# A change to a kernel

A Trainium2 kernel in raw Bass. Each change is traced through the code before it is run; then its result is given, and at the end why.

## The inputs

From the reference program:

~~~python
D_MODEL = 1024
BATCH = 1
SEQ = 256
DEPTH = 2
HEAD_DIM = 64
ATT_WIDTH = D_MODEL // 2
ATT_HEADS = ATT_WIDTH // HEAD_DIM
SG_WIDTH = D_MODEL // 4
SG_GROUPS = 4
SG_GROUP_DIM = SG_WIDTH // SG_GROUPS
CONV_WIDTH = D_MODEL // 4
MIX_WIDTH = ATT_WIDTH + SG_WIDTH + CONV_WIDTH
Q_OFF = 0
K_OFF = Q_OFF + ATT_WIDTH
V_OFF = K_OFF + ATT_WIDTH
SGU_OFF = V_OFF + ATT_WIDTH
SGV_OFF = SGU_OFF + SG_WIDTH
CA_OFF = SGV_OFF + SG_WIDTH
CG_OFF = CA_OFF + CONV_WIDTH
IN_COLS = CG_OFF + CONV_WIDTH
MOBA_BLOCK = 256
MOBA_TOPK = 3
Q_CHUNK = 128
SG_CHUNK = 128
CONV_TAPS = 31
ROPE_THETA = 10000.0
N_EXPERTS = 16
N_EXPERT_GROUPS = 4
EXPERTS_PER_GROUP = N_EXPERTS // N_EXPERT_GROUPS
TOP_K = 2
D_EXPERT = D_MODEL // 2
LN_EPS = 1e-5
NEG = -1e30
DEEPNORM_ALPHA = (2.0 * DEPTH) ** 0.25
DEEPNORM_BETA = (8.0 * DEPTH) ** -0.25
kernel_name = "hymba_moba_gmlp_conformer_grouped_moe"
_drawn_inputs = setup_inputs
def setup_inputs(seed: int = 0) -> dict:
    key = jax.random.key(seed)
    ks = jax.random.split(key, 24)
    f32 = jnp.float32
    nrm = lambda k, shape, sc: jax.random.normal(k, shape, f32) * sc
    gain = lambda k, shape: 1.0 + 0.02 * jax.random.normal(k, shape, f32)
    return {
        "x": jax.random.normal(ks[0], (BATCH, SEQ, D_MODEL), f32),
        "ln_in_g": gain(ks[1], (D_MODEL,)),
        "ln_in_b": nrm(ks[2], (D_MODEL,), 0.02),
        "w_in": nrm(ks[3], (DEPTH, D_MODEL, IN_COLS), D_MODEL ** -0.5),
        "w_out": nrm(ks[4], (DEPTH, MIX_WIDTH, D_MODEL), MIX_WIDTH ** -0.5 * DEEPNORM_BETA),
        "sg_ln_g": gain(ks[5], (DEPTH, SG_WIDTH)),
        "sg_ln_b": nrm(ks[6], (DEPTH, SG_WIDTH), 0.02),
        "sg_w": nrm(ks[7], (DEPTH, SG_GROUPS, SG_CHUNK, SG_CHUNK), SG_CHUNK ** -0.5),
        "sg_b": gain(ks[8], (DEPTH, SG_GROUPS, SG_CHUNK)),
        "conv_w": nrm(ks[9], (DEPTH, CONV_TAPS, CONV_WIDTH), CONV_TAPS ** -0.5),
        "conv_b": nrm(ks[10], (DEPTH, CONV_WIDTH), 0.02),
        "conv_ln_g": gain(ks[11], (DEPTH, CONV_WIDTH)),
        "conv_ln_b": nrm(ks[12], (DEPTH, CONV_WIDTH), 0.02),
        "ln_mix_g": gain(ks[13], (DEPTH, D_MODEL)),
        "ln_mix_b": nrm(ks[14], (DEPTH, D_MODEL), 0.02),
        "w_router": nrm(ks[15], (D_MODEL, N_EXPERTS), D_MODEL ** -0.5),
        "router_bias": nrm(ks[16], (N_EXPERTS,), 0.01),
        "w_gate": nrm(ks[17], (DEPTH, N_EXPERTS, D_MODEL, D_EXPERT), D_MODEL ** -0.5),
        "w_up": nrm(ks[18], (DEPTH, N_EXPERTS, D_MODEL, D_EXPERT), D_MODEL ** -0.5),
        "w_down": nrm(ks[19], (DEPTH, N_EXPERTS, D_EXPERT, D_MODEL), D_EXPERT ** -0.5 * DEEPNORM_BETA),
        "ln_ffn_g": gain(ks[20], (DEPTH, D_MODEL)),
        "ln_ffn_b": nrm(ks[21], (DEPTH, D_MODEL), 0.02),
    }
def setup_inputs(seed=0):
    import zlib
    import numpy as np
    out = dict(_drawn_inputs(seed))
    spreads = {}
    factors = {'sg_ln_g': 14.596,
     'sg_ln_b': 17.202,
     'sg_b': 4.627,
     'conv_b': 3.012,
     'conv_ln_g': 4.413,
     'conv_ln_b': 8.0}
    for name, (base, spread) in spreads.items():
        noise = np.random.default_rng([zlib.crc32(name.encode()), seed]).standard_normal(out[name].shape)
        drawn = base * np.exp(spread * noise) if base else spread * noise
        out[name] = __import__('jax').numpy.asarray(drawn.astype(out[name].dtype))
    for name, factor in factors.items():
        out[name] = (out[name] * factor).astype(out[name].dtype)
    return out
~~~

## The kernel

This version passes the check below. Parts that the changes do not touch are left out, as marked.

~~~python
import math
from contextlib import ExitStack
import numpy as np
import concourse.bass as bass
from concourse import mybir
ALU = mybir.AluOpType
ACT = mybir.ActivationFunctionType
AX_X = mybir.AxisListType.X
AX_XY = mybir.AxisListType.XY
F32 = mybir.dt.float32
BF16 = mybir.dt.bfloat16
I32 = mybir.dt.int32
F32R = mybir.dt.float32r
P = 128
SEQ = 256
TB = SEQ // P
D = 1024
KC = D // P
DEPTH = 2
HD = 64
HEADS = 8
ATT = HEADS * HD
SG = 256
GROUPS = 4
CV = 256
CB = CV // P
TAPS = 31
PAD = TAPS - 1
EXPERTS = 16
EGROUPS = 4
PER_GROUP = EXPERTS // EGROUPS
DE = 512
FC = DE // P
PAIRS = EXPERTS // 2
SLOTS = 64
ROUNDS = SEQ // SLOTS
EPS = 1e-5
NEG = -1e30
ALPHA = (2.0 * DEPTH) ** 0.25
SCALE = HD ** -0.5
BANK = 512
STRIP = 32
UNIT = 4096
RING = 8
SLABS = 5 + 2
PAIR_UNITS = 6
LAYER_UNITS = SLABS + PAIR_UNITS * PAIRS
WHOLE = (1, 2, 3, 4, 5, 6)
SLAB_COLS = [2048, 0, 512, 1536, 1024]
GROUP = 4
TURNS = GROUP * PAIR_UNITS // RING
ITERS = PAIRS // GROUP
assert GROUP * PAIR_UNITS % RING == 0
KEEP_START, KEEP_MIX, KEEP_ROUTER, KEEP_SLOTS = 18, 6, 18, 6
TR_ACT, TR_DVE = 2 * TB, 2 * TB
T_COS, T_SIN, T_IOTA, T_TIE, T_ID, T_FOLD, T_BEFORE, T_MASK = 0, 64, 128, 192, 208, 336, 352, 480
T_COLS = T_MASK + 256
# ... lines 58 to 64 stand in the diff
    t = np.zeros((P, T_COLS), np.float32)
    half = HD // 2
    inv = (10000.0 ** (-np.arange(half, dtype=np.float64) / half)).astype(np.float32)
    ang = np.arange(SEQ, dtype=np.float32)[:, None] * inv[None, :]
    for b in range(TB):
        t[:, T_COS + b * half:T_COS + (b + 1) * half] = np.cos(ang[b * P:(b + 1) * P].astype(np.float64))
        t[:, T_SIN + b * half:T_SIN + (b + 1) * half] = np.sin(ang[b * P:(b + 1) * P].astype(np.float64))
    t[:, T_IOTA:T_IOTA + SLOTS] = 1 + np.arange(SLOTS)
    t[:, T_TIE:T_TIE + 16] = (np.arange(4)[None, :] < np.arange(4)[:, None]).reshape(-1)
    r = np.arange(P)
    t[:, T_ID:T_ID + P] = r[:, None] == r[None, :]
    t[:, T_FOLD:T_FOLD + EXPERTS] = r[:, None] % STRIP == np.arange(EXPERTS)[None, :]
    t[:, T_BEFORE:T_BEFORE + P] = r[:, None] < r[None, :]
    t[:, T_MASK + P:T_MASK + 2 * P] = np.where(r[None, :] > r[:, None], np.float32(NEG), np.float32(0))
    return t
def trunk(nc, x, ln_in_g, ln_in_b, w_in, w_out, sg_ln_g, sg_ln_b, sg_w, sg_b, conv_w, conv_b,
          conv_ln_g, conv_ln_b, ln_mix_g, ln_mix_b, w_router, router_bias, w_gate, w_up, w_down,
          ln_ffn_g, ln_ffn_b, table, out):
    with ExitStack() as ctx:
        def sb(name, shape, dt=F32):
            return ctx.enter_context(nc.sbuf_tensor(name, [P] + shape, dt))
        def sem(name):
            return ctx.enter_context(nc.semaphore(name))
        bank = [ctx.enter_context(nc.psum_tensor(f"bank{i}", [P, BANK], F32)) for i in range(8)]
        ring = sb("ring", [RING, UNIT])
        ring_at = nc.sbuf_base - 4 * RING * UNIT
        h = sb("h", [TB, D])
        acc = h
        mix = sb("mix", [TB, D])
        mix_at = nc.sbuf_base - 4 * TB * D
        normal = mix
        xT_area = sb("xT_area", [KC * SEQ])
        xT = xT_area[:, :].rearrange("p (c t) -> p c t", c=KC)
        xT_at = nc.sbuf_base - 4 * KC * SEQ
        area_a = sb("area_a", [3072])
        area_a_at = nc.sbuf_base - 4 * 3072
        area_b = sb("area_b", [3072])
        area_b_at = nc.sbuf_base - 4 * 3072
        uv = sb("uv", [TB, 2 * SG])
        uv_at = nc.sbuf_base - 4 * TB * 2 * SG
        piece_area = sb("piece_area", [2 * TB * D - TB * 2 * SG])
        v_rows = mix[:, :, 0:ATT]
        glu = sb("glu", [CB, PAD + SEQ])
        conv = mix[:, 0, 0:CB * SEQ].rearrange("p (c t) -> p c t", c=CB)
        ln_par = sb("ln_par", [2, D])
# ... lines 110 to 123 left out
        mask_bf = sb("mask_bf", [2 * P], BF16)
        half_neg = sb("half_neg", [1])
        stats = sb("stats", [TB, 2, 6])
        mv = sb("mv", [TB, 2])
        n_ln = TB + DEPTH * LN_TILES
        var_eps = sb("var_eps", [n_ln])
        rstd = sb("rstd", [n_ln])
        row_max = sb("row_max", [TB, HEADS])
        neg_max = sb("neg_max", [TB, HEADS])
        row_sum = sb("row_sum", [TB, HEADS])
        row_inv = sb("row_inv", [TB, HEADS])
        gsum = sb("gsum", [3, TB * EGROUPS])
        mask_row = sb("mask_row", [TB, EXPERTS], BF16)
        wsum = sb("wsum", [2, TB])
        fullest = sb("fullest", [DEPTH], I32)
        slot = sb("slot", [TB, EXPERTS])
        gate = sb("gate", [TB, EXPERTS])
        slot_gate = sb("slot_gate", [2])
        qk_rows = area_a[:, 0:2048].rearrange("p (b n) -> p b n", b=TB)
        prob0 = area_a[:, 0:1024].rearrange("p (h k) -> p h k", h=HEADS)
        prob1 = area_a[:, 1024:3072].rearrange("p (h k) -> p h k", h=HEADS)
        part_logits = area_a[:, 2560:2816].rearrange("p (b t) -> p b t", b=TB)
        conv_sig = area_a[:, 2048:2560].rearrange("p (c t) -> p c t", c=CB)
        by_cos = [area_b[:, i * 1024:i * 1024 + 512] for i in range(2)]
        by_sin = [area_b[:, i * 1024 + 512:i * 1024 + 1024] for i in range(2)]
        qkT = area_b[:, 0:2048].rearrange("p (i c t) -> p i c t", i=2, c=HEADS // 2)
        probT = area_b[:, :].rearrange("p (g n) -> p g n", g=6)
        pick_w = area_b[:, 0:256].rearrange("p (b s) -> p b s", b=TB)
        silu = area_b[:, 512:1024]
        hid = area_b[:, 1024:1536]
        hidT = area_b[:, 1536:2048].rearrange("p (c s) -> p c s", c=FC)
        unread = area_b[:, 2464:2720]
        sgw_rows = area_a[:, 0:1024].rearrange("p (n s) -> p n s", n=DEPTH * GROUPS)
        taps_rows = area_a[0:DEPTH * TAPS + DEPTH, 1024:1280]
        sgb_rows = area_a[0:DEPTH * GROUPS, 1280:1408]
        orders = area_b[:, 0:3 * P]
        cmp = area_b[:, 2048:2048 + 2 * TB * EXPERTS * PER_GROUP].rearrange("p (i n) -> p i n", i=2)
        rt_e, score, biased, rank, sel = (
            area_b[:, 2304 + 32 * i:2336 + 32 * i].rearrange("p (b e) -> p b e", b=TB) for i in range(5))
        x_hi = nc.alloc_sbuf_tensor_at("x_hi", [P, KC, SEQ], F32R, offset=xT_at)
        x_lo = nc.alloc_sbuf_tensor_at("x_lo", [P, KC, SEQ], F32R, offset=area_b_at)
        w_split = [nc.alloc_sbuf_tensor_at(f"w_split{i}", [P, 2, BANK], F32R,
                                           offset=area_a_at + i * 4096 if i < 3 else area_b_at + 8192)
                   for i in range(SPLITS)]
        xi_hi = nc.alloc_sbuf_tensor_at("xi_hi", [P, KC, SEQ], F32R, offset=uv_at)
# ... lines 169 to 175 stand in the diff
        back = nc.alloc_sbuf_tensor_at("back", [P, TB, P], F32R, offset=area_b_at + 1024)
        n_hi = nc.alloc_sbuf_tensor_at("n_hi", [P, TB, D], F32R, offset=uv_at)
        n_lo = nc.alloc_sbuf_tensor_at("n_lo", [P, TB, D], F32R, offset=uv_at + 4 * TB * D)
        y_hi = nc.alloc_sbuf_tensor_at("y_hi", [P, D], F32R, offset=mix_at)
        y_lo = nc.alloc_sbuf_tensor_at("y_lo", [P, D], F32R, offset=mix_at + 4 * D)
        ident = tab[:, T_ID:T_ID + P]
        iota = tab[:, T_IOTA:T_IOTA + SLOTS]
        fold = tab[:, T_FOLD:T_FOLD + EXPERTS]
        tie = tab[:, T_TIE:T_TIE + 16].rearrange("p (i j) -> p i j", i=4)
        x_in = [sem(f"x_in{b}") for b in range(TB)]
        table_in = sem("table_in")
        setup_in = sem("setup_in")
        small_in = sem("small_in")
        par_in = sem("par_in")
        col_par_in = sem("col_par_in")
        out_done = sem("out_done")
        landed = [sem(f"landed{i}") for i in range(RING)]
        first_half_in = sem("first_half_in")
        used = sem("used")
        casts = sem("casts")
        pool_const = sem("pool_const")
        sgw_masked = sem("sgw_masked")
        setup_pe = sem("setup_pe")
        setup_copied = sem("setup_copied")
        norm_ready = sem("norm_ready")
        h_ready = sem("h_ready")
        result_ready = sem("result_ready")
        ln_var = sem("ln_var")
        ln_rstd = sem("ln_rstd")
        tr_pe = sem("tr_pe")
        tr_act = sem("tr_act")
        tr_dve = sem("tr_dve")
        sig_ready = sem("sig_ready")
        gain_step = sem("gain_step")
        gelu_ready = sem("gelu_ready")
        sgv_ready = sem("sgv_ready")
        conv_step = sem("conv_step")
        glu_ready = sem("glu_ready")
        convT_pe = sem("convT_pe")
        spatial_pe = sem("spatial_pe")
        conv_ln_done = sem("conv_ln_done")
        conv_out = sem("conv_out")
        sg_out = sem("sg_out")
        rot_products = sem("rot_products")
        rot_done = sem("rot_done")
        v0_pe = sem("v0_pe")
# ... lines 222 to 236 left out
        in_chunk_used = sem("in_chunk_used")
# ... lines 238 to 257 left out
        class Pass:
            def __init__(self, name, used_sem, landed_sems, unit0, used0, pair0, rounds):
# ... lines 260 to 265 left out
                self.used = used_sem
# ... lines 267 to 273 left out
        for l in range(DEPTH):
            m = Pass("main", used, landed, l * LAYER_UNITS + SLABS, l * LAYER_UNITS + SLABS, l * PAIRS, 1)
            m.s = main_sems
            more_used = sem(f"more{l}_used")
            more_landed = [sem(f"more{l}_landed{i}") for i in range(RING)]
            o = Pass("more", more_used, more_landed, l * LAYER_UNITS + SLABS, RING, 0, ROUNDS - 1)
            o.s = moe_sems(f"more{l}")
            passes.append((m, o))
        def unit_at(n):
            return ring[:, n % RING, :]
        def wait_unit(pe, n):
            pe.wait_ge(landed[n % RING], 16 * (n // RING + 1))
# ... lines 286 to 289 left out
        def _(sp):
# ... lines 291 to 313 left out
            def load_slab(l, i, n):
                if n >= RING:
                    sp.wait_ge(used, n - RING + 1)
# ... lines 317 to 326 left out
                else:
                    sp.dma_start(dst, src).then_inc(landed[n % RING], 16)
            def load_pairs(l, ps, pairs, rnd, it):
                for j in range(pairs):
                    first = it * (2 * GROUP) + 2 * j
                    for u in range(PAIR_UNITS):
                        k = PAIR_UNITS * j + u
                        turn = rnd * (ITERS * GROUP * PAIR_UNITS) + it * (GROUP * PAIR_UNITS)
                        sp.wait_ge(ps.used, turn + (ps.used0 + k - RING + 1))
                        at = (ps.unit0 + k) % RING
# ... lines 337 to 352 left out
            for l in range(DEPTH):
                main, more = passes[l]
                for i in range(SLABS):
                    load_slab(l, i, l * LAYER_UNITS + i)
# ... lines 357 to 367 left out
                with sp.If(n > SLOTS):
                    sp.wait_ge(used, (l + 1) * LAYER_UNITS)
                    sp.sem_inc(more.used, RING)
# ... lines 371 to 373 left out
                    sp.wait_ge(more.used, RING + (ROUNDS - 1) * PAIRS * PAIR_UNITS)
# ... lines 375 to 379 left out
        def _(pe):
# ... lines 381 to 398 left out
                for half in range(2):
                    dst = bank[2 * b + half]
                    for c in range(4):
                        mm = pe.transpose(dst[:, c * P:(c + 1) * P], src[:, b, 4 * half + c::KC], ident)
                    mm.then_inc(tr_pe, 1)
            def shift_strips():
                for n in range(DEPTH):
                    for c in range(KC):
                        q = c % 4 * STRIP
                        mm = pe.matmul(bank[5][q:q + STRIP, n:n + 1], w_rt[:, c, :], col_par[:, 2 * n + 1, 1, c:c + 1],
                                       start=c < 4, stop=c >= 4)
                mm.then_inc(shift_pe, 1)
            def wait_xT(l, stage, b):
                pe.wait_ge(tr_act, TR_ACT * l + TB * (stage // 2) + b + 1)
                pe.wait_ge(tr_dve, TR_DVE * l + TB * (stage // 2) + b + 1)
            def block_slab(n, b, dst):
                wait_unit(pe, n)
                w = unit_at(n).rearrange("p (c n) -> p c n", c=KC)
                for c in range(KC):
                    mm = pe.matmul(dst[:, :], xT[:, c, b * P:(b + 1) * P], w[:, c, :],
                                   start=c == 0, stop=c == KC - 1)
                if b == TB - 1:
                    mm.then_inc(used, 1)
                return mm
            def product(l, i, b):
                n, k0 = i // KC, i % KC
                if k0 % 4 == 0:
                    pe.wait_ge(x_lo_ready, 2 * TB * l + TB * (k0 // 4) + b + 1)
                pe.wait_ge(w_lo_ready, 2 * KC * l + i + 1)
                w = w_split[i % SPLITS]
                for k, (x, part) in enumerate(((x_hi, 0), (x_hi, 1), (x_lo, 0))):
                    mm = pe.matmul(bank[4 + 2 * b + n][:, :], x[:, k0, b * P:(b + 1) * P], w[:, part, :],
                                   start=k0 == 0 and k == 0, stop=k0 == KC - 1 and k == 2)
                    if k0 == KC - 1 and b == 0 and k == 0:
                        mm.then_inc(used, 1)
                if b == TB - 1:
                    mm.then_inc(chunk_used, 1)
                return mm
            def in_product(l, i, b):
                n, c = i // KC, i % KC
                if i == 0:
                    pe.wait_ge(xi_hi_ready, TB * l + b + 1)
                    pe.wait_ge(xi_lo_ready, TB * l + b + 1)
                if b == 0:
# ... lines 443 to 457 stand in the diff
                groups_before = rnd * ITERS + it
                def nth(name, j, k=1, per=1):
                    pe.wait_ge(s[name], pairs_before * per + ((ps.pair0 + j) * per + k))
                def nth_group(name, g, k, per):
                    pe.wait_ge(s[name], groups_before * per + ((ps.pair0 // GROUP + g) * per + k))
                def landed_unit(k):
                    at = (ps.unit0 + k) % RING
                    turns = rnd * (ITERS * TURNS * 16) + it * (TURNS * 16)
                    pe.wait_ge(ps.landed[at], turns + 16 * ((ps.load0 + k) // RING + 1))
                    return ring[:, at, :]
                def gather(g, chunks):
                    for c in chunks:
                        if c >= 2:
                            nth_group("xe", g, c - 1, KC)
                        elif c == 0 and g:
                            nth("back", GROUP * g - 1)
                            nth("slot_gate", GROUP * g - 1)
                        for b in range(TB):
                            if c == 0:
                                nth_group("pick", g, b + 1, TB)
                            for part in (n_hi, n_lo):
                                mm = pe.matmul(bank[c % 2][:, :], part[:, b, c::KC], pick[:, b, :],
                                               start=b == 0 and part is n_hi, stop=b == TB - 1 and part is n_lo)
                        mm.then_inc(s["gathered"], 1)
                def turn_pick(j):
                    nth("pick_w", j)
                    for b in range(TB):
                        mm = pe.transpose(bank[j % 2][:, b * P:(b + 1) * P], pick_w[:, b, :], ident)
                    mm.then_inc(s["pick_t"], 1)
                def gate_up(j):
                    g, at = j // GROUP, (j % GROUP) * P
                    if ps.main and j in WHOLE:
                        for m in range(2):
                            w = [landed_unit(PAIR_UNITS * j + 2 * m + e) for e in range(2)]
                            for k in range(KC):
                                if j % GROUP == 0 and m == 0:
                                    if k == 4:
                                        gather(g, range(4, KC))
                                    nth_group("xe", g, k + 1, KC)
                                for e in range(2):
                                    mm = pe.matmul(bank[2 + m][e * SLOTS:(e + 1) * SLOTS, :],
                                                   xe[:, k, at + e * SLOTS:at + (e + 1) * SLOTS],
                                                   w[e][:, k * DE:(k + 1) * DE], start=k == 0, stop=k == KC - 1)
                                    if k == KC - 1:
                                        mm.then_inc(ps.used, 1)
                        return
                    for u in range(4):
# ... lines 505 to 515 left out
                        mm.then_inc(ps.used, 1)
# ... lines 517 to 521 left out
                def down(j):
                    nth("hidT", j)
                    if ps.main and j in WHOLE:
                        w = [landed_unit(PAIR_UNITS * j + 4 + e) for e in range(2)]
                        for n in range(2):
                            for k in range(FC):
                                for e in range(2):
# ... lines 529 to 532 left out
                                    if n and k == FC - 1:
                                        mm.then_inc(ps.used, 1)
# ... lines 535 to 537 left out
                    for u in range(2):
# ... lines 539 to 549 left out
                        mm.then_inc(ps.used, 1)
                def combine(j, parts):
                    for k in parts:
# ... lines 553 to 559 left out
                        elif j:
# ... lines 561 to 564 left out
                        mm.then_inc(s["comb"], 1)
                fullest_here = None
                gather(0, range(0, 4))
                for j in range(pairs):
                    if ps.main and j == pairs - 1:
                        pe.wait_ge(routed, l + 1)
                        fullest_here = pe.value_load(fullest[0:1, l:l + 1], min_val=0, max_val=SEQ)
                    gate_up(j)
                    if j == 0:
                        turn_pick(0)
                        turn_hid(0)
                    else:
                        combine(j - 1, (0, 1))
                        turn_hid(j)
                        combine(j - 1, (2, 3))
                        turn_pick(j)
                    down(j)
                    if (j + 1) % GROUP == 0 and j + 1 < pairs:
                        gather((j + 1) // GROUP, range(0, 4))
                combine(pairs - 1, range(4))
                return fullest_here
            pe.wait_ge(pool_const, 4)
            keep_clock(5, KEEP_START)
            pe.wait_ge(table_in, 16)
            for l in range(DEPTH):
                u0 = l * LAYER_UNITS
                for b in range(TB):
                    pe.wait_ge(norm_ready, 2 * TB * l + b + 1)
                    turn(normal, b)
                wait_xT(l, 0, TB - 1)
                w = unit_at(u0).rearrange("p (c n) -> p c n", c=KC)
                for k in (2, 3, 0, 1):
                    if l == 0 and k == 2:
                        pe.wait_ge(first_half_in, 16)
                    elif k == (2, 0)[l == 0]:
                        wait_unit(pe, u0)
                    for c in range(KC):
                        mm = pe.matmul(bank[4 + k // 2][:, (k % 2) * SEQ:(k % 2 + 1) * SEQ],
                                       w[:, c, k * P:(k + 1) * P], xT[:, c, :], start=c == 0, stop=c == KC - 1)
                mm.then_inc(used, 1)
                if l == 0:
                    setup()
                for i in range(IN_CHUNKS):
                    if l == 0 and i == KC:
# ... lines 609 to 622 stand in the diff
                        for hp in range(HEADS // 2):
                            mm = pe.transpose(bank[2 * i + b][:, hp * P:(hp + 1) * P],
                                              qk_rows[:, b, i * ATT + hp * P:i * ATT + (hp + 1) * P], ident)
                        mm.then_inc(qkT_pe, 1)
                pe.wait_ge(gelu_ready, TB * (l + 1))
                pe.wait_ge(qkT_act, 4 * l + 2)
                for par in range(2):
                    pe.matmul(bank[6 + par][:, :], ident_bf[:, :],
                              mask_bf[:, P:2 * P].unsqueeze(1).to_broadcast([P, 4, P]), start=True, stop=False,
                              skip_group_check=True)
                for hp in range(HEADS // 2):
                    for par in range(2):
                        q = slice(par * HD, (par + 1) * HD)
                        mm = pe.matmul(bank[6 + par][:, hp * P:(hp + 1) * P], qkT[q, 0, hp, 0:P], qkT[q, 1, hp, 0:P],
                                       start=False, stop=True, skip_group_check=True)
                        if hp == HEADS // 2 - 1:
                            mm.then_inc(scores_pe, 1)
                pe.wait_ge(qkT_act, 4 * (l + 1))
                for i in range(4):
                    pe.matmul(bank[i][:, :], ident_bf[:, :],
                              mask_bf[:, :].unsqueeze(1).to_broadcast([P, 2, 2 * P]), start=True, stop=False,
                              skip_group_check=True)
                for hp in range(HEADS // 2):
                    for par in range(2):
                        q = slice(par * HD, (par + 1) * HD)
                        mm = pe.matmul(bank[2 * (hp // 2) + par][:, (hp % 2) * SEQ:(hp % 2 + 1) * SEQ],
                                       qkT[q, 0, hp, P:2 * P], qkT[q, 1, hp, :],
                                       start=False, stop=True, skip_group_check=True)
                        if hp % 2 == 1:
                            mm.then_inc(scores_pe, 1)
                pe.wait_ge(conv_ln_done, TB * (l + 1))
                pe.wait_ge(v_ready, TB * l + 1)
                pe.wait_ge(sgv_ready, TB * (l + 1))
                mixed = bank[4][:, :].rearrange("p (b n) -> p b n", b=TB)
                for g in range(GROUPS):
                    mm = pe.matmul(mixed[:, :, g * HD:(g + 1) * HD], sgwT[:, l, g, :],
                                   uv[:, :, SG + g * HD:SG + (g + 1) * HD], start=True, stop=True)
                mm.then_inc(spatial_pe, 1)
                block_slab(u0 + 4, 1, bank[5])
                for g in range(6):
                    pe.wait_ge(prob_ready, 3 * l + g // 2 + 1)
                    for i in range(4):
                        src = prob0[:, 4 * g + i, :] if g < 2 else prob1[:, 2 * g - 4 + i // 2, (i % 2) * P:(i % 2 + 1) * P]
                        mm = pe.transpose(bank[(g + 6) % 8][:, i * P:(i + 1) * P], src, ident)
# ... lines 667 to 740 left out
        def _(act):
# ... lines 742 to 760 left out
            def in_w_high(l, i):
                n = l * LAYER_UNITS + 1 + i // KC
                if i % KC == 0:
                    act.wait_ge(landed[n % RING], 16 * (n // RING + 1))
                if i >= IN_SPLITS:
                    act.wait_ge(in_chunk_used, IN_CHUNKS * l + i - IN_SPLITS + 1)
                act.activation(in_hi[i % IN_SPLITS][:, :], unit_at(n)[:, i % KC * BANK:(i % KC + 1) * BANK], ACT.Copy)\
                   .then_inc(in_hi_ready, 1)
            def w_high(l, i):
                n = l * LAYER_UNITS + 5 + i // KC
                if i % KC == 0:
                    act.wait_ge(landed[n % RING], 16 * (n // RING + 1))
# ... lines 773 to 795 left out
            def experts(l, ps, pairs, rnd, it):
# ... lines 797 to 806 left out
                                       scale=col_par[:, 2 * l + 1, 0, c:c + 1], bias=col_par[:, 2 * l + 1, 1, c:c + 1])\
                           .then_inc(s["xe"], 1)
                for j in range(pairs):
                    if j % GROUP == 0:
                        tokens(j // GROUP)
                    act.wait_ge(ps.used, units_before + (ps.used0 + PAIR_UNITS * j + (2 if ps.main and j in WHOLE else 3)))
                    act.activation(silu, bank[2][:, :], ACT.Silu).then_inc(s["silu"], 1)
                    nth("pick_t", j)
                    act.activation(unread, bank[j % 2][:, 0:SEQ], ACT.Copy, accum_out=slot_gate[:, j % 2:j % 2 + 1])\
                       .then_inc(s["slot_gate"], 1)
                    nth("slot_gate", j)
                    if ps.main and j == 0:
                        act.wait_ge(h_ready, 2 * TB * (l + 1))
                    for n in range(2):
                        if n == 0:
                            nth("down_half", j)
                        else:
                            act.wait_ge(ps.used, units_before + (ps.used0 + PAIR_UNITS * (j + 1)))
                        act.activation(y_hi[:, n * BANK:(n + 1) * BANK], bank[5 + n][:, :], ACT.Copy,
                                       scale=slot_gate[:, j % 2:j % 2 + 1]).then_inc(s["y_hi"], 1)
            act.preload_act_table(ACT.Identity)
            act.wait_ge(col_par_in, 16 * 6)
            for l in range(DEPTH):
                scaled_columns(3 * l, 2 * l, [(0, 0), (1, 0)])
                in_x_high(l)
                for i in range(IN_SPLITS):
                    in_w_high(l, i)
                act.wait_ge(used, l * LAYER_UNITS + 1)
                act.activation(conv_sig, bank[5][:, :].rearrange("p (c t) -> p c t", c=CB), ACT.Sigmoid)\
                   .then_inc(sig_ready, 1)
                if l == 0:
                    act.wait_ge(setup_pe, DEPTH + 1)
                    nt = DEPTH * TAPS + DEPTH
                    act.activation(tapsT[:, :, :], bank[3][:, 0:CB * nt].rearrange("p (c k) -> p c k", c=CB), ACT.Copy)\
                       .then_inc(taps_copied, 1)
                    act.activation(sgbT[:, :], bank[3][:, 256:256 + DEPTH * GROUPS], ACT.Copy)
                    for n in range(DEPTH):
                        ins = act.activation(sgwT[:, n, :, :], bank[6 + n][:, :].rearrange("p (g t) -> p g t", g=GROUPS),
                                             ACT.Copy)
                    ins.then_inc(setup_copied, 1)
                for i in range(IN_SPLITS, IN_CHUNKS):
                    in_w_high(l, i)
                next_params(ln_mix_g[l], ln_mix_b[l], 2 * TB * l + TB)
                act.wait_ge(used, l * LAYER_UNITS + 4)
                for b in range(TB):
                    act.activation(uv[:, b, :], bank[6 + b][:, :], ACT.Gelu_apprx_tanh).then_inc(gelu_ready, 1)
                act.wait_ge(v0_pe, l + 1)
                act.activation(v_rows[:, 0, :], bank[5][:, :], ACT.Copy).then_inc(v_ready, 1)
                for b in range(TB):
                    for i in range(2):
                        act.wait_ge(qkT_pe, 4 * l + 2 * b + i + 1)
                        act.activation(qkT[:, i, :, b * P:(b + 1) * P],
                                       bank[2 * i + b][:, :].rearrange("p (c t) -> p c t", c=4), ACT.Copy)\
                           .then_inc(qkT_act, 1)
                act.wait_ge(conv_ln_done, TB * (l + 1))
                act.activation(mix[:, :, ATT + SG:D], mix[:, :, ATT + SG:D], ACT.Silu).then_inc(conv_out, 1)
                for qb in range(TB):
                    act.wait_ge(max_ready, TB * l + qb + 1)
                    for hd in range(HEADS):
                        if qb == 0:
                            src, dst = bank[6 + hd % 2][:, (hd // 2) * P:(hd // 2 + 1) * P], prob0[:, hd, :]
                        else:
                            src = bank[2 * (hd // 4) + hd % 2][:, (hd // 2 % 2) * SEQ:(hd // 2 % 2 + 1) * SEQ]
                            dst = prob1[:, hd, :]
                        act.activation(dst, src, ACT.Exp, bias=neg_max[:, qb, hd:hd + 1], scale=SCALE,
                                       accum_out=row_sum[:, qb, hd:hd + 1]).then_inc(exp_done, 1)
                act.wait_ge(used, l * LAYER_UNITS + 5)
                act.activation(v_rows[:, 1, :], bank[5][:, :], ACT.Copy).then_inc(v_ready, 1)
                for g in (1, 3, 5):
                    act.wait_ge(probT_pe, 6 * l + g + 1)
                    act.activation(probT[:, g, :], bank[(g + 6) % 8][:, :], ACT.Copy).then_inc(probT_act, 1)
                act.wait_ge(probT_pe, 6 * (l + 1))
                for i in range(SPLITS - 1):
                    w_high(l, i)
                x_high(l)
                act.wait_ge(tr_pe, 4 * (3 * l + 2))
                for i in range(SPLITS - 1, 2 * KC):
                    w_high(l, i)
                normal_high(l, 0)
                half_turned(l, 0)
                if l == 0:
                    act.wait_ge(shift_pe, 1)
                    act.activation(shift_logits[:, :], bank[5][:, 0:DEPTH], ACT.Copy).then_inc(shift_copied, 1)
                    act.wait_ge(shift_copied, 1)
                strips_out(l, 0)
                normal_high(l, 1)
                half_turned(l, 1)
                strips_out(l, 1)
                act.wait_ge(router_pe, l + 1)
                act.activation(rt_e[:, :, :], bank[5][:, 64:64 + TB * EXPERTS].rearrange("p (b e) -> p b e", b=TB),
                               ACT.Exp, scale=-1.0).then_inc(router_exp, 1)
                main, more = passes[l]
                experts(l, main, PAIRS, 0, 0)
                act.wait_ge(routed, l + 1)
# ... lines 901 to 968 left out
        def _(dve):
# ... lines 970 to 1022 left out
            def in_w_low(l, i):
                dve.wait_ge(in_hi_ready, IN_CHUNKS * l + i + 1)
                at, cols = (l * LAYER_UNITS + 1 + i // KC) % RING, slice(i % KC * BANK, (i % KC + 1) * BANK)
                dve.tensor_tensor(in_lo[at][:, cols], ring[:, at, cols], in_hi[i % IN_SPLITS][:, :].bitcast(F32),
                                  ALU.subtract).then_inc(in_lo_ready, 1)
            def w_low(l, i):
                dve.wait_ge(w_hi_ready, 2 * KC * l + i + 1)
                w, c = w_split[i % SPLITS], OUT_CHUNKS[i % KC]
                dve.tensor_tensor(w[:, 1, :], unit_at(l * LAYER_UNITS + 5 + i // KC)[:, c * BANK:(c + 1) * BANK],
# ... lines 1032 to 1112 left out
            def experts(l, ps, pairs, rnd, it):
# ... lines 1114 to 1151 left out
                for j in range(pairs):
                    nth("silu", j)
                    dve.wait_ge(ps.used, units_before + (ps.used0 + PAIR_UNITS * j + 4))
# ... lines 1155 to 1168 left out
                            picks((j + 1) // GROUP)
                        weighted_picks(j + 1)
                    for n in range(2):
                        nth("y_hi", j, n + 1, 2)
                        half = slice(n * BANK, (n + 1) * BANK)
                        dve.scalar_tensor_tensor(out=y_lo[:, half], in0=bank[5 + n][:, :],
                                                 scalar=slot_gate[:, j % 2:j % 2 + 1], in1=y_hi[:, half].bitcast(F32),
                                                 op0=ALU.mult, op1=ALU.subtract).then_inc(s["y_lo"], 1)
                for parts in ((0, 1), (2, 3)):
                    add_back(pairs - 1, parts)
                    sum_stats(pairs - 1, parts)
                dve.wait_ge(s["stats"], 4 * (rnd * ITERS + it + (l + 1 if ps.main else 1)))
                return fullest_here
            x_norm = []
            for b in range(TB):
                dve.wait_ge(x_in[b], 16)
                x_norm.append(norm_stats(h[:, b, :], b, D))
            for b in range(TB):
                norm_center(x_norm[b], h[:, b, :], b)
            dve.wait_ge(col_par_in, 16 * 6)
            for l in range(DEPTH):
                scaled_columns(3 * l, 2 * l)
                in_x_low(l)
                for i in range(IN_SPLITS):
                    in_w_low(l, i)
                if l == 0:
                    dve.wait_ge(pool_const, 4)
                dve.wait_ge(sig_ready, l + 1)
                dve.tensor_tensor(glu[:, :, PAD:PAD + SEQ], bank[4][:, :].rearrange("p (c t) -> p c t", c=CB),
                                  conv_sig, ALU.mult).then_inc(glu_ready, 1)
                dve.wait_ge(glu_ready, l + 1)
                dve.wait_ge(h_ready, 2 * TB * l + TB)
                if l == 0:
                    dve.wait_ge(taps_copied, 1)
                for k in range(TAPS):
                    for cb in range(CB):
                        n = CB * k + cb
                        tap = tapsT[:, cb, l * TAPS + k:l * TAPS + k + 1]
                        src = glu[:, cb, k:k + SEQ]
                        if k == 0:
                            ins = dve.tensor_scalar(conv[:, cb, :], src, tap,
                                                    tapsT[:, cb, DEPTH * TAPS + l:DEPTH * TAPS + l + 1], ALU.mult, ALU.add)
                        else:
                            dve.wait_ge(conv_step, CB * TAPS * l + n - 1)
# ... lines 1213 to 1220 stand in the diff
                    dve.tensor_copy(ident_bf[:, :], ident).then_inc(casts, 1)
                    dve.tensor_copy(mask_bf[:, :], orders[:, P:3 * P]).then_inc(casts, 1)
                    dve.wait_ge(casts, 3)
                dve.wait_ge(used, l * LAYER_UNITS + 3)
                rotary_products(l, 0)
                rotary_products(l, 1)
                dve.wait_ge(convT_pe, l + 1)
                layer_norms(lambda b: bank[4][:, b * CV:(b + 1) * CV], lambda b: mix[:, b, ATT + SG:D],
                            cv_ln[:, l, 0, :], cv_ln[:, l, 1, :], CV, conv_ln_done)
                dve.wait_ge(gelu_ready, TB * (l + 1))
                layer_norms(lambda b: uv[:, b, SG:2 * SG], lambda b: uv[:, b, SG:2 * SG],
                            sg_ln[:, l, 0, :], sg_ln[:, l, 1, :], SG, sgv_ready)
                for qb in range(TB):
                    for i in range((2, 4)[qb]):
                        dve.wait_ge(scores_pe, 6 * l + 2 * qb + i + 1)
                        if qb == 0:
                            src = bank[6 + i][:, :].rearrange("p (h k) -> p h k", h=4)
                            dst = row_max[:, 0, i::2]
                        else:
                            src = bank[i][:, :].rearrange("p (h k) -> p h k", h=2)
                            dst = row_max[:, 1, 4 * (i // 2) + i % 2:4 * (i // 2) + i % 2 + 3:2]
                        ins = dve.tensor_reduce(dst, src, AX_X, ALU.max)
                    step(ins)
                    dve.tensor_scalar(neg_max[:, qb, :], row_max[:, qb, :], -SCALE, None, ALU.mult).then_inc(max_ready, 1)
                over_sums(l, 0, 0, HEADS)
                dve.wait_ge(spatial_pe, l + 1)
                for b in range(TB):
                    for g in range(GROUPS):
                        ins = dve.scalar_tensor_tensor(
                            out=mix[:, b, ATT + g * HD:ATT + (g + 1) * HD],
                            in0=bank[4][:, b * SG + g * HD:b * SG + (g + 1) * HD],
                            scalar=sgbT[:, l * GROUPS + g:l * GROUPS + g + 1],
                            in1=uv[:, b, g * HD:(g + 1) * HD], op0=ALU.add, op1=ALU.mult)
                ins.then_inc(sg_out, 1)
                over_sums(l, 1, 0, HEADS // 2)
                over_sums(l, 1, HEADS // 2, HEADS)
                for g in (0, 2, 4):
                    dve.wait_ge(probT_pe, 6 * l + g + 1)
                    dve.tensor_copy(probT[:, g, :], bank[(g + 6) % 8][:, :]).then_inc(probT_dve, 1)
                for i in range(SPLITS - 1):
                    w_low(l, i)
                x_low(l)
                for i in range(SPLITS - 1, 2 * KC):
                    w_low(l, i)
                    if i in (KC + 2, KC + 4):
                        dve.wait_ge(chunk_used, 2 * KC * l + KC)
                        residual(l, (i - KC - 2) // 2, 0)
                for b in range(TB):
                    if b == 0:
                        dve.wait_ge(proj_pe, l + 1)
                    else:
                        dve.wait_ge(chunk_used, 2 * KC * (l + 1))
# ... lines 1273 to 1316 left out
~~~

## The check

Each version is built for the chip and then run in the instruction-level simulator with its race detector on. The run must end, and the outputs must be finite and agree with the reference within bounds. A version can fail by a data race, a semaphore race, a deadlock, NaN or inf, wrong values, a read of memory that it has not written, or a refusal by the build. The simulator fills memory that was never written with NaN and refuses most reads of bytes that still belong to an earlier tile. The race detector takes semaphore waits and drains, with what follows from them, as order. Queue order serves between TensorE's matmuls and transposes, except in the row-tile case below; on another engine it does not order a compute instruction's write after an earlier compute instruction's read, whatever the distance. It also counts as data races, when nothing orders them, two engines on one PSUM bank and 32-partition quadrant, reads included; two matmuls from different row tiles of one tiling mode into one bank and quadrant; and two Pool instructions in which different Q7 cores both read or both write the same 16 partitions, the cores being counted from each operand's start partition. A wait on an engine's compute instruction covers its earlier compute instructions. Most reads of SBUF or PSUM bytes last written under another tensor's name are refused, padding included.

## Change 1, to the kernel above

~~~diff
--- before.py
+++ after.py
@@ -58,7 +58,9 @@
 OUT_CHUNKS = [4, 5, 6, 7, 0, 1, 2, 3]
 SPLITS = 4
 IN_SPLITS = 7
-IN_CHUNKS = 2 * KC
+IN_SLABS = 3
+IN_CHUNKS = IN_SLABS * KC
+IN_BANKS = ((0, 1), (2, 3), (6, 7))
 LN_TILES = 4 * TB
 COL_NORMS = 2 * DEPTH
 def constants():
@@ -169,7 +171,7 @@
         xi_lo = nc.alloc_sbuf_tensor_at("xi_lo", [P, KC, SEQ], F32R, offset=area_b_at + 4096)
         in_hi_at = [uv_at + 8192 + 2048 * i for i in range(4)] + [area_b_at + 2048, area_a_at + 6144, area_a_at + 10240]
         in_hi = [nc.alloc_sbuf_tensor_at(f"in_hi{i}", [P, BANK], F32R, offset=at) for i, at in enumerate(in_hi_at)]
-        in_slots = sorted({(l * LAYER_UNITS + 1 + n) % RING for l in range(DEPTH) for n in range(2)})
+        in_slots = sorted({(l * LAYER_UNITS + 1 + n) % RING for l in range(DEPTH) for n in range(IN_SLABS)})
         in_lo = {at: nc.alloc_sbuf_tensor_at(f"in_lo{at}", [P, UNIT], F32R, offset=ring_at + 4 * UNIT * at) for at in in_slots}
         xe = nc.alloc_sbuf_tensor_at("xe", [P, KC, GROUP * P], F32, offset=xT_at)
         pick = nc.alloc_sbuf_tensor_at("pick", [P, TB, GROUP * P], F32R, offset=area_a_at + 8192)
@@ -443,15 +445,12 @@
                     pe.wait_ge(in_lo_ready, IN_CHUNKS * l + i + 1)
                 w_hi, w_lo = in_hi[i % IN_SPLITS][:, :], in_lo[(l * LAYER_UNITS + 1 + n) % RING][:, c * BANK:(c + 1) * BANK]
                 for k, (x, w) in enumerate(((xi_hi, w_hi), (xi_lo, w_hi), (xi_hi, w_lo))):
-                    mm = pe.matmul(bank[2 * n + b][:, :], x[:, c, b * P:(b + 1) * P], w,
+                    mm = pe.matmul(bank[IN_BANKS[n][b]][:, :], x[:, c, b * P:(b + 1) * P], w,
                                    start=c == 0 and k == 0, stop=c == KC - 1 and k == 2)
                     if b == TB - 1 and k == 1:
                         mm.then_inc(in_chunk_used, 1)
                 if b == TB - 1 and c == KC - 1:
                     mm.then_inc(used, 1)
-            def rows_slab(n, banks):
-                for b in range(TB):
-                    block_slab(n, b, bank[banks[b]])
             def experts(l, ps, pairs, rnd, it):
                 s = ps.s
                 pairs_before = rnd * PAIRS + it * GROUP
@@ -609,14 +608,13 @@
                         pe.wait_ge(setup_copied, 1)
                     for b in range(TB):
                         in_product(l, i, b)
-                rows_slab(u0 + 3, (6, 7))
+                block_slab(u0 + 4, 0, bank[5]).then_inc(v0_pe, 1)
                 pe.wait_ge(conv_step, CB * TAPS * (l + 1))
                 for b in range(TB):
                     for cb in range(CB):
                         mm = pe.transpose(bank[4][:, b * CV + cb * P:b * CV + (cb + 1) * P],
                                           conv[:, cb, b * P:(b + 1) * P], ident)
                 mm.then_inc(convT_pe, 1)
-                block_slab(u0 + 4, 0, bank[5]).then_inc(v0_pe, 1)
                 pe.wait_ge(rot_done, 2 * TB * (l + 1))
                 for b in range(TB):
                     for i in range(2):
@@ -1213,8 +1211,11 @@
                             ins = dve.scalar_tensor_tensor(out=conv[:, cb, :], in0=src, scalar=tap,
                                                            in1=conv[:, cb, :], op0=ALU.mult, op1=ALU.add)
                         ins.then_inc(conv_step, 1)
-                    if k % 2 == 1 and IN_SPLITS + k // 2 < IN_CHUNKS:
-                        in_w_low(l, IN_SPLITS + k // 2)
+                    if k < 2 * (2 * KC - IN_SPLITS):
+                        if k % 2 == 1:
+                            in_w_low(l, IN_SPLITS + k // 2)
+                    elif k + IN_SPLITS - 2 * KC + IN_SPLITS < IN_CHUNKS:
+                        in_w_low(l, k + IN_SPLITS - 2 * KC + IN_SPLITS)
                 if l == 0:
                     dve.wait_ge(small_in, 16 * 7)
                     dve.tensor_copy(before_bf[:, :], orders[:, 0:P]).then_inc(casts, 1)
~~~

### Trace

1. The hunks in order.
 - Constants: `IN_SLABS = 3`, `IN_CHUNKS` goes from 16 to 24, and `IN_BANKS` names banks 0/1, 2/3 and 6/7.
 - `in_slots`: three units per layer get an `in_lo` alias on the ring.
 - `in_product`: the bank comes from `IN_BANKS[n][b]`. `rows_slab` is removed.
 - PE layer loop: `rows_slab(u0 + 3, (6, 7))` is gone. `block_slab(u0 + 4, 0, bank[5]).then_inc(v0_pe, 1)` moves from after the `convT_pe` transposes to before `pe.wait_ge(conv_step, ...)`.
 - DVE convolution loop: a new interleave of `in_w_low` for chunks 16..23.

2. Ring slots. LAYER_UNITS = 7 + 48 = 55. Layer 0 splits units 1, 2, 3, which sit in slots 1, 2, 3. Layer 1 splits units 56, 57, 58, which sit in slots 0, 1, 2. `in_slots` becomes {0, 1, 2, 3}, and every key used by `in_w_low` and `in_product` exists. ACT reads `unit_at(n)` after `landed`, and DVE overwrites the same bytes only after `in_hi_ready`. The alias is safe in that direction.

3. The count of `used`. Slab 0 gives 1. The split slabs 1, 2 and 3 each give 1, at c = 7, b = 1. Slab 4 gives 1 in `block_slab` at b = 1. The values 2, 3, 4, 5 keep their meaning, so the loader and `act.wait_ge(used, l * LAYER_UNITS + 4)` still agree with the PE.

4. DVE interleave by hand. The threshold is 2 * (16 - 7) = 18. k = 1 gives chunk 7 and k = 17 gives chunk 15. k = 18 gives 18 + 7 - 16 + 7 = 16, and k = 25 gives 23. k = 26 would give 24 and is excluded. Each of chunks 7..23 appears once, in order. `in_lo_ready` reaches 24 per layer, matching `IN_CHUNKS * l + i + 1`.

5. Could these loops deadlock? ACT chunk 16 needs `in_chunk_used` of 10, DVE chunk 16 needs `in_hi_ready` of 17, and PE chunk 16 needs `in_lo_ready` of 17, issued at k = 18. PE waits for `conv_step` only after chunk 23, and DVE never waits for anything PE does after that point inside the taps. No cycle forms.

6. Banks. Banks 6 and 7 hold the turned `sgw` in layer 0, read by ACT before `setup_copied`. PE waits for that at i == KC, before chunk 16. For bank 5, the moved `block_slab` overwrites what `conv_sig` was read from. ACT issues that Sigmoid before `in_w_high` of chunk 7, and PE has waited for `in_lo_ready` of 24, which DVE posts after its own wait for `in_hi_ready` of 24. A wait on an engine's compute instruction covers its earlier compute instructions, so bank 5 is ordered.

7. The moved block also signals `v0_pe`. Who relies on it? ACT does `act.wait_ge(v0_pe, l + 1)` and then `act.activation(v_rows[:, 0, :], bank[5][:, :], ACT.Copy)`. `v_rows = mix[:, :, 0:ATT]`, so `v_rows[:, 0, :]` is mix[:, 0, 0:512]. `conv = mix[:, 0, 0:CB * SEQ]` is also mix[:, 0, 0:512]. The two views are the same 2048 bytes per partition.

8. What ordered them before? PE waited for `conv_step` of 62 * (l + 1), transposed `conv[:, cb, ...]` into bank 4, and only afterwards ran the matmuls that incremented `v0_pe`. ACT's wait for `v0_pe` therefore covered both the DVE taps and the PE reads. Now `v0_pe` fires before the `conv_step` wait.

9. Do ACT's other waits restore it? For l = 0, ACT before the copy has waited for `in_chunk_used` up to 24 - 7 = 17, for `used` of 4 and for `v0_pe` of 1. The most they imply about DVE is `in_lo_ready` of 24, posted after tap k = 25. Taps 26..30 each still read and write `conv`, and nothing ACT waits for covers them. The `next_params` body is left out, and its argument 2 * TB * l + TB resembles an `h_ready` count. In layer 0 the DVE taps themselves wait for `h_ready` of TB before starting, so a wait for that count does not order their end.

10. The PE side is worse placed. The transposes reading `conv[:, cb, b * P:(b + 1) * P]` are issued after the `v0_pe` increment. No printed ACT wait between `v0_pe` and the copy covers `convT_pe`; ACT first waits for `conv_ln_done` after the copy and the qkT moves. The ACT write of mix[:, 0, 0:512] is thus unordered with the PE reads and with the DVE writes of the last taps. This is a data race, with V rows mixing into the convolution when it hits.

11. A second place is the operands of slab 3. `xi_lo` is at area_b bytes 4096..12288, and `in_hi[4]` is at 2048..4096. DVE does `dve.wait_ge(used, l * LAYER_UNITS + 3)` and then calls `rotary_products`, whose targets `by_cos` and `by_sin` cover area_b bytes 0..8192. `used` of 3 ends slab 2 only. Slab 3 now reads `xi_lo` too, where `block_slab` read `xT`.

12. How far is PE known to be then? DVE's chunk 23 needs `in_hi_ready` of 24, which needs `in_chunk_used` of 17, so chunk 16 is past its `xi_lo` reads. Chunk 17 reads `xi_lo` c = 1 at bytes 5120..6144, inside `by_cos[1]`. Chunk 18 reads `in_hi[4]`, inside `by_sin[0]`. Neither is ordered by printed lines. The body of `rotary_products` is left out, so a wait inside cannot be excluded, though the printed wait for slab 2 is the one at the call.

13. `qk_rows` covers area_a bytes 0..8192 and `in_hi[5]` is at 6144..8192, last read by chunk 19. The writer of `qk_rows` is left out, so this stays open. The Gelu writes to `uv`, over `xi_hi`, wait for `used` of 4, which now ends the last `xi_hi` read, so that one closes.

14. Weighing. No new operand breaks a rule, so the build should go through; counts match and no cycle was found. The clearest fault is `v_rows[:, 0, :]` against `conv`, since the moved `v0_pe` no longer stands behind `conv_step` and the transposes. The area_b overlap with slab 3's `xi_lo` and `in_hi[4]` is a second unordered pair. Wrong values could follow, but a race detector that works on waits should report the unordered accesses first. The forecast is a data race.

Verdict before the run: it fails with a data race (chance of passing: 3 in 100).

### Result

The version failed with a data race.

~~~text
RaceCondition: Single-core race (core 0)
WRITE(area_b) without proper synchronization with prior op READ(in_hi4_61) which is PE instruction #190, but this WRITE is only synchronized with PE instructions through #178.
Prior Instruction I-905 :  PE Matmult out=[dt.float32@bank7_set:[[512, 128], [1, 512]]] in=[dt.float32r@in_hi4_61_set:[[512, 128], [1, 512]], dt.float32r@xi_lo_56_set+640:[[2048, 128], [1, 128]]] start_tensor_calc=False stop_tensor_calc=False tile_size=(128, 128) tile_position=(0, 0)  update:S[in_chunk_used]++1
Current Instruction I-5475 : DVE TensorTensor out=[dt.float32@area_b_set+512:[[3072, 128], [1, 512]]] in=[dt.float32@bank0_set:[[512, 128], [1, 512]], dt.float32@tab_set+64:[[352, 128], [0, 16], [1, 32]]] op=AluOpType.mult  update:S[rot_products]++1
Prior Instruction Traceback:
  File 
~~~

## Trying a fix

Steps 11 and 12 found it: PE #190 is chunk 18's second-block `xi_lo` product reading `in_hi4`, #178 its counterpart in chunk 16, and the write is `by_sin[0]`. Steps 7 to 10 hold too: ACT's V copy over `conv` needs a wait for `convT_pe`.

~~~diff
--- before.py
+++ after.py
@@ -850,4 +850,5 @@
                     act.activation(uv[:, b, :], bank[6 + b][:, :], ACT.Gelu_apprx_tanh).then_inc(gelu_ready, 1)
                 act.wait_ge(v0_pe, l + 1)
+                act.wait_ge(convT_pe, l + 1)
                 act.activation(v_rows[:, 0, :], bank[5][:, :], ACT.Copy).then_inc(v_ready, 1)
                 for b in range(TB):
@@ -1223,5 +1224,5 @@
                     dve.tensor_copy(mask_bf[:, :], orders[:, P:3 * P]).then_inc(casts, 1)
                     dve.wait_ge(casts, 3)
-                dve.wait_ge(used, l * LAYER_UNITS + 3)
+                dve.wait_ge(used, l * LAYER_UNITS + 4)
                 rotary_products(l, 0)
                 rotary_products(l, 1)
~~~

A `used` count of 4 ends chunk 23, so every read of `xi_lo` and `in_hi` precedes the rotary writes. `convT_pe` follows both the taps and the transposes, so the V copy is ordered. Neither wait closes a cycle: chunk 23 needs only work placed before the DVE wait, and the transposes need only `conv_step`. Left-out bodies, such as the writer of `qk_rows` if it does not wait for `rot_products`, are the remaining risk. Chance of passing: 88 in 100.

The patched version passed the check.

The run confirms that the two waits together leave no reported race and no deadlock; it was not made on a chip. Neither wait was tested alone, so the `convT_pe` hunk is not proven. The patch cures the fault. It gives up the overlap of the rotary products with slab 3 and of V's copy with the transposes. "the transposes need only `conv_step`" is false: `block_slab(u0 + 4, 0, bank[5])` precedes them and waits for slab 4.

## Why change 1 failed

The deciding rule comes from the check's text: semaphore waits and drains, with what follows from them, give order between engines. In the passing kernel `IN_CHUNKS` was 16 and slab 3 went through `rows_slab`, reading `xT` and the ring, so `used` of 3 ended the last read of the staging buffers. The Trainium skill's architecture overview calls unsynchronised concurrent access a real hazard. Whether DVE would in fact overtake chunk 18 on a chip is timing, not run.

The trace in hindsight. Steps 11 and 12 reach the reported pair exactly. Step 14 calls the `v_rows` and `conv` overlap "The clearest fault" and this "a second unordered pair"; the message reports the `area_b` pair, which does not refute the other. Step 12's doubt, "a wait inside cannot be excluded", is settled: none ordered that write. The message does not name the `conv` race of steps 7 to 10. By the printed lines it is likely real, and the patched version closes it, though no run shows it by itself. Step 13's doubt over `qk_rows` concerns a left-out writer; no message names it, and the patched version passed.

To carry over. When more slabs are moved onto a split path with staging buffers that alias later scratch, recheck each wait that releases those bytes, since a literal count such as `+ 3` still marks the old last reader. When a signalling matmul is moved ahead of a wait, list what its consumers got from that wait.
